# Modulated layer norm, gated recurrence, neighbourhood attention, output projection and layer norm

A Trainium2 kernel in Tile, and a series of changes to it. Each change is traced through the code, then its result is given.

The kernel handles 2048 tokens in two halves of 1024; `startup` normalises and modulates the first half into `hts`, split into a high and a low float32r part, and each projection on TensorE sums three products in PSUM. `vproj` stores attention values token by token in `nv_d`, and `part` and `window` copy them into `nw_d` as four column windows of 32, from which `Prep.v` loads a tile of four grid rows for each key block. `first_half` runs eight head pairs: `weave` mixes one pair's attention with the dense stream of the next, and some of the jobs at 32 positions prepare the second half's input in `hs`. Tile orders accesses by the order in which the code traces writes and reads, and each tag's slots pass on when the last reader of a tile is done.

## The inputs

The reference program's inputs, by name, type and shape:

~~~text
x: float32 [1, 2048, 1024]
c: float32 [1, 1024]
ada_w: float32 [1, 1024, 3072]
ada_b: float32 [1, 3072]
w_in: float32 [1, 1024, 9216]
lb_logits: float32 [2, 1, 1024]
hg_norm_g: float32 [1, 128]
rpb: float32 [1, 16, 15, 31]
w_out: float32 [1, 2048, 1024]
ln_g: float32 [1, 1024]
ln_b: float32 [1, 1024]
~~~

## The kernel

This version passes the check below. Parts that the changes do not touch are left out, as marked.

~~~python
import math
from contextlib import ExitStack, contextmanager, nullcontext
from itertools import chain
import concourse.bass as bass
import concourse.tile as tile
from concourse import mybir
from concourse.masks import make_identity
from concourse._compat import with_exitstack
F32 = mybir.dt.float32
F32R = mybir.dt.float32r
U32 = mybir.dt.uint32
AF = mybir.ActivationFunctionType
ALU = mybir.AluOpType
PSUM = bass.MemoryType.PSUM
D = 1024
SEQ = 2048
P = 128
KT = D // P
HALF = 1024
GRP = 512
NHEAD = 8
NPAIR = 8
GW = 64
BIG = -1.0e30
ECAP = 1.0e18
ALPHA = 2.0 ** 0.25
LN_EPS = 1e-5
PRI = 1500
RMS_EPS = 1e-6
KS = (0, 8, 24, 32)
WR = 4
@with_exitstack
def body(ctx: ExitStack, tc: tile.TileContext, t):
# ... lines 34 to 37 left out
    cp = ctx.enter_context(tc.tile_pool(name="cp", bufs=1))
    pp = ctx.enter_context(tc.tile_pool(name="pp", bufs=2, space=PSUM))
    main = ctx.enter_context(ExitStack())
    hp = main.enter_context(tc.tile_pool(name="hp", bufs=1))
    wp = main.enter_context(tc.tile_pool(name="wp", bufs=2))
    sh = main.enter_context(tc.tile_pool(name="sh", bufs=2))
    cur = {}
    @contextmanager
    def psum_phase(name, psb, pmap={}):
        with tc.tile_pool(name="p" + name, bufs=1, space=PSUM, reuse_waits="tile") as q:
            cur.update(psum=q, ps=psb, map=pmap)
            yield
    @contextmanager
    def phase(name, bufs, smap={}):
        with tc.tile_pool(name=name, bufs=1, reuse_waits="tile") as p:
            cur.update(pool=p, bufs=bufs, smap=smap)
            yield
    def dram(name, shape, dt=F32):
        if name in t:
            return t[name]
        return nc.dram_tensor(name, shape, dt, kind="Internal").ap()
    yq = [dram(f"yq{i}", (P, 4, SEQ)) for i in range(4)]
    yT = [yq[i // 4][:, i % 4, :] for i in range(16)]
    gate_d = dram("gate_d", (8, P))
    c_d = dram("c_d", (D,))
    hs = [dram(f"hs{k}", (P, 2, HALF)) for k in range(KT)]
    op_d = [dram(f"op{i}", (P, HALF)) for i in range(NHEAD)]
    qb_d = [dram(f"qb{i}", (P, HALF)) for i in range(NHEAD)]
    sg_d = [dram(f"sgd{i}", (P, HALF)) for i in range(NHEAD)]
    nq_d = [dram(f"nq{i}", (P, 512)) for i in range(NPAIR)]
    nk_d = [dram(f"nk{i}", (P, 768)) for i in range(NPAIR)]
    nv_d = [dram(f"nv{i}", (SEQ, 256)) for i in range(4)]
    nw_d = [dram(f"nw{i}", (4, SEQ // 2, 256)) for i in range(4)]
    emid_d = dram("emid", (NPAIR, 3, P, 960))
    ebot_d = dram("ebot", (NPAIR, 3, P, 768))
    ng_d = [dram(f"ng{i}", (P, 512)) for i in range(NPAIR)]
    nb_d = dram("nb_d", (120, 3072))
    tedge = dram("tedge", (NPAIR, 3, 16, 15, 2, 32))
    tint = dram("tint", (NPAIR, 3, 16, 22, 2, 32))
    wo_d = [dram(f"wod{i}", (2, P, 512)) for i in range(16)]
    cnt = [0]
    def nm(s):
        cnt[0] += 1
        return f"{s}_{cnt[0]}"
    def tl(tag, dt=F32, shape=None):
        if tag in cur["smap"]:
            tag = cur["smap"][tag]
            return sh.tile([P, 512], dt, tag=tag, name=nm(tag), bufs=SH[tag])
        return cur["pool"].tile([P, 512] if shape is None else shape, dt, tag=tag, name=nm(tag), bufs=cur["bufs"].get(tag, 1))
    def short(dt=F32):
        return tl("s", dt)
    def ps(tag="mx"):
        if tag == "pj":
            return pp.tile([P, 512], F32, tag=tag, name=nm("pj"))
        tag = cur["map"].get(tag, tag)
        return cur["psum"].tile([P, 512], F32, tag=tag, name=nm("ps"), bufs=cur["ps"][tag])
    act.preload_act_table_set("natural_log_exp_and_others")
    ident = cp.tile([P, P], F32, name="ident")
    make_identity(nc, ident)
    ones = cp.tile([P, P], F32R, name="ones")
    pool.memset(ones.bitcast(F32), 1.0)
    eps_ln = cp.tile([P, 1], F32, name="eps_ln")
    pool.memset(eps_ln, LN_EPS)
    eps_rms = cp.tile([P, 1], F32, name="eps_rms")
    pool.memset(eps_rms, RMS_EPS)
    adab = cp.tile([P, 24], F32, name="adab")
    adab1 = cp.tile([P, KT], F32, name="adab1")
    shift = cp.tile([P, KT], F32, name="shift")
    scale1 = cp.tile([P, KT], F32, name="scale1")
    gatec = cp.tile([P, KT], F32, name="gatec")
    mod = {}
    def pinned(ins):
        return ins if cur.get("manual") else tc.keep_in_program_order(ins)
    def paced(ins):
        mm = next(i for i in reversed(nc.cur_bb.bb.instructions) if i.engine == mybir.EngineType.PE)
        tc.add_manual_dep(ins.ins, mm.name, mybir.DependencyInfo(mybir.DependencyClass.Sync, mybir.DependencyReason.DATA), reason="paced")
        return ins
    gsum = cp.tile([P, KT], F32, name="gsum")
# ... lines 116 to 131 left out
    def rstd_of(dst, var):
        n = dst.shape[1]
        v = cp.tile([P, n], F32, tag=f"rs_v{n}", name=nm("v"), bufs=2)
        dve.tensor_scalar(v, var, 1.0, LN_EPS, op0=ALU.mult, op1=ALU.add)
        l = cp.tile([P, n], F32, tag=f"rs_l{n}", name=nm("l"), bufs=2)
# ... lines 137 to 142 left out
    def x_load(g, pre=None):
        xs = []
        for i in range(4):
            xt = [pre if pre and i == 0 else tl("x"), tl("x")]
            r0 = g * GRP + i * P
            for a in range(2):
                dma(xt[a], x[r0:r0 + P, a * 512:(a + 1) * 512])
            xs.append(xt)
        return xs
    def x_stats(xs, pin=lambda x: x):
        mv = cp.tile([P, 4, 2], F32, tag="xmv", name=nm("xmv"), bufs=2)
        for i in range(4):
            x_stat(xs[i], mv[:, i, :], pin)
        return x_rate(mv)
    def x_stat(xt, mv, pin=lambda x: x):
        st = cp.tile([P, 2, 6], F32, tag="bnst", name=nm("bnst"), bufs=4)
# ... lines 159 to 161 left out
    def x_rate(mv):
        r = cp.tile([P, 4], F32, tag="xr", name=nm("xr"), bufs=2)
        rstd_of(r, mv[:, :, 1])
        b = cp.tile([P, 4], F32, tag="xb", name=nm("xb"), bufs=2)
        dve.scalar_tensor_tensor(b, mv[:, :, 0], -1.0, r, op0=ALU.mult, op1=ALU.mult)
        return mv, r, b
    def x_scale(xs, how, a, on_act=2):
        mv, r, b = how
        for i in range(4):
            if i < on_act:
                act.activation(xs[i][a], xs[i][a], AF.Identity, scale=r[:, i:i + 1], bias=b[:, i:i + 1])
            else:
                dve.tensor_scalar(xs[i][a], xs[i][a], mv[:, i, 0:1], r[:, i:i + 1], op0=ALU.subtract, op1=ALU.mult)
    def h_piece(xs, k, hi, lo, early=False):
        pt = ps("hx")
        for i in range(4):
            pe.transpose(pt[:, i * P:(i + 1) * P], xs[i][k // 4][:, (k % 4) * P:(k % 4 + 1) * P], ident)
        tmp = short()
        act.activation(tmp, pt, AF.Identity, scale=scale1[:, k:k + 1], bias=shift[:, k:k + 1])
        if early:
            act.activation(hi, tmp, AF.Copy)
            return lambda: dve.tensor_tensor(lo, tmp, hi, op=ALU.subtract)
        dve.tensor_copy(hi, tmp)
        dve.tensor_tensor(lo, tmp, hi, op=ALU.subtract)
    hts = {}
    def h_alloc():
        for g in range(2):
            for k in range(KT):
                for s in range(2):
                    hts[g, k, s] = hp.tile([P, GRP], F32R, tag=f"h{g}_{k}_{s}", name=nm("h"))
    def load_split(src, nb, alloc=None, pri=PRI, raws=None):
        his, los = [], []
        with tc.high_priority(offset=pri):
            for i in range(nb):
                raw = raws() if raws else wp.tile([P, 512], F32, tag="wraw", name=nm("wr"), bufs=WR)
# ... lines 197 to 199 left out
                else:
                    hi = wp.tile([P, 512], F32R, tag="whi", name=nm("wh"), bufs=4)
                    lo = wp.tile([P, 512], F32R, tag="wlo", name=nm("wl"), bufs=4)
# ... lines 203 to 207 left out
    def proj_mm(pz, his, los, g, k):
        wh = his[k // 4][:, (k % 4) * P:(k % 4 + 1) * P]
        wl = los[k // 4][:, (k % 4) * P:(k % 4 + 1) * P]
        for n, (a, b) in enumerate(((wh, hts[g, k, 0]), (wh, hts[g, k, 1]), (wl, hts[g, k, 0]))):
            pe.matmul(pz, a, b, start=(k == 0 and n == 0), stop=(k == KT - 1 and n == 2))
    def vproj(src, dst, half, feed=None, w=None, t2s=(0, 1)):
        his, los = w or (feed.take(4) if feed else load_split(lambda i: src[:, i * 512:(i + 1) * 512], 4))
        for t2 in t2s:
            pzs = [ps("pj"), ps("pj")]
            for k in range(KT):
                wh, wl = (w[k // 2][:, (k % 2) * 256:(k % 2 + 1) * 256] for w in (his, los))
                for tp in range(2):
                    for i in range(2):
                        g, o = divmod(((t2 * 2 + tp) * 2 + i) * P, GRP)
                        hh, hl = (hts[g, k, s][:, o:o + P] for s in range(2))
                        for n, (a, b) in enumerate(((hh, wh), (hh, wl), (hl, wh))):
                            pe.matmul(pzs[tp][:, i * 256:(i + 1) * 256], a, b, start=(k == 0 and n == 0 and i == 0), stop=(k == KT - 1 and n == 2), skip_group_check=True)
                if k % 2:
                    if k == KT - 1:
                        for tp, pz in enumerate(pzs):
                            v = tl("vo")
                            with tc.high_priority(offset=PRI):
                                act.activation(v, pz, AF.Copy)
                                r0 = half * HALF + (t2 * 2 + tp) * 256
                                dma(dst[r0:r0 + 256].rearrange("(i p) c -> p i c", p=P), v.rearrange("p (i c) -> p i c", c=256))
                    if feed and t2:
                        feed.free(1)
                    yield k
    lbt = cp.tile([P, 16], F32, name="lbt")
    l1m = cp.tile([P, 16], F32, name="l1m")
    lg = cp.tile([P, 16], F32, name="lbl")
# ... lines 239 to 246 left out
    normg = cp.tile([P, 1], F32, name="normg")
    sfb, pdb, pd_i, msk = [], [], [0], {}
    def hgrn_init():
        p = cur["pool"]
        msk["mskd"] = p.tile([P, 3, 32], F32, tag="mskd", name="mskd")
        dma(msk["mskd"], t["mskd"])
        for i in range(2):
            b = p.tile([P, 2 * P], F32, tag=f"pdb{i}", name=f"pdb{i}")
            pool.memset(b, 0.0)
            pdb.append(b)
        for u in range(NHEAD):
            sfb.append(p.tile([P, P], F32, tag=f"sfb{u}", name=f"sfb{u}"))
    def sigmoid(e):
        dve.tensor_scalar_min(e, e, ECAP)
        act.activation(e, e, AF.Ln, bias=1.0)
        act.activation(e, e, AF.Exp, scale=-1.0)
    def rms_out(u, g, o_sb, sg, tok, lag=1):
        sq = tl("t")
        act.activation(sq, o_sb, AF.Square)
# ... lines 266 to 281 left out
    def v4(tl, b):
        return tl.rearrange("p (n c) -> p n c", c=b)
    HCOL = (("f", 2048), ("b", 3072), ("q", 0), ("i", 1024), ("g", 4096))
    KUS = 0.68
# ... lines 286 to 331 left out
    HTOT = 2 * len(HCOL) * KT * KUS
# ... lines 333 to 344 left out
    def hgrn(u, half, st, tail):
        zs, qs, sgs, vts = st["e"], st["q"], st["sg"], st["v"]
        S = {}
# ... lines 348 to 351 left out
        def rates(d, g):
            col = d * 8 + u
            e = zs[d, g]
            dve.tensor_scalar_min(e, e, ECAP)
            L = tl("g")
            act.activation(L, e, AF.Ln, bias=1.0)
            c = tl("c")
            act.activation(c, e, AF.Ln, scale=lbt[:, col:col + 1], bias=1.0)
            r = tl("g")
            act.activation(r, L, AF.Exp, scale=-1.0, bias=l1m[:, col:col + 1])
            dve.tensor_tensor(e, e, r, op=ALU.mult)
            for b in range(4):
                lo, hi = b * P, (b + 1) * P
                if d == 0:
                    sl = slice(lo, hi)
                else:
                    sl = slice(hi - 1, lo - 1 if lo else None, -1)
                dve.tensor_tensor_scan(c[:, sl], c[:, sl], L[:, sl], 0.0, op0=ALU.add, op1=ALU.subtract)
            return c, e
# ... lines 371 to 526 left out
    HSUM = 54
    def hgrn_tail(u, half, sgs, ubs, decs, qibs, os_, decb_all):
        R = None
# ... lines 530 to 535 left out
        for g in (1, 0):
            po = os_[g]
            pend = []
            for b in range(3, -1, -1):
# ... lines 540 to 549 left out
                R = rn
# ... lines 551 to 585 left out
    def bias_rows():
        rp = cp.tile([120, 62], F32, name="rp")
# ... lines 588 to 594 left out
        def put(j, i0, i1, kc0, dk, s0, ds):
            n = i1 - i0
            o = j * 1024 + i0 * 64 + kc0
            dst = bass.AP(nbt.tensor, nbt[:, o:o + 1].offset, [[nbt.ap[0][0], 120], [64 + dk, n], [32, 2], [1, 16]])
            src = bass.AP(rp.tensor, rp[:, s0:s0 + 1].offset, [list(rp.ap[0]), [ds, n], [31, 2], [1, 16]])
            pinned(dve.tensor_scalar(dst, src, 8.0, None, op0=ALU.mult))
# ... lines 601 to 606 left out
    def bias_pair(p):
        src = nb_d[p * 15:(p + 1) * 15].rearrange("r (q m) -> r q m", m=64)
        pinned(dma(tint[p].rearrange("j q r h k -> r (j q) (h k)")[7:15], src[3:11]))
        pinned(dma(tedge[p].rearrange("j q r h k -> r (j q) (h k)"), src))
    JT = (0, 1, 1, 2)
    def table_ap(tab, nrow, jt, nq, row0, n):
        base = tab[jt, 0, row0, 0, 0:1]
        return bass.AP(tab.tensor, base.offset, [[64, nq], [nrow * 64, 16], [1, n * 64]])
    def load_bias(p, j, kind):
        bt = tl("bias", shape=[P, cur["bias"], 2, 32])
        bf = bt.rearrange("p a h k -> p (a h k)")
        jt = JT[j]
        if kind == "mid":
            dma(bf, emid_d[p, jt])
        elif kind == "top":
            dma(bf[0:64, 0:11 * 64], table_ap(tint[p], 22, jt, 4, 4, 11))
            dma(bf[64:128, 0:8 * 64], table_ap(tedge[p], 15, jt, 4, 4, 8))
            pool.memset(bf[64:128, 8 * 64:11 * 64], BIG)
        else:
            dma(bf[:, 0:768], ebot_d[p, jt])
        return bt
    def flat(tab, offset, *dims):
        return bass.AP(tab.tensor, offset, [list(d) for d in dims])
    def part(p2, r0):
        for j in range(4):
            src, to = nv_d[p2][r0 * GW + KS[j], 0:1], nw_d[p2][j, r0 * 32, 0:1]
            paced(dma(flat(to, to.offset, (512, 16), (32 * 256, 8), (1, 512)), flat(src, src.offset, (512, 16), (GW * 256, 8), (1, 512))))
    def window(p2, j, half):
        src, to = nv_d[p2][half * HALF + KS[j], 0:1], nw_d[p2][j, half * (HALF // 2), 0:1]
        paced(dma(flat(to, to.offset, (32 * 256, 16), (1, 32 * 256)), flat(src, src.offset, (GW * 256, 16), (1, 32 * 256))))
    def expand():
        for _ in range(8):
            yield
        def put(dst, row, off, width, tab, jt, nrow, row0, nq, n):
            src = tab[jt, 0, row0, 0, 0:1]
            to = dst[row, off:off + 1]
            paced(dma(flat(to, to.offset, (width, 16), (16 * width, nq), (1, n * 64)), flat(src, src.offset, (nrow * 64, 16), (64, nq), (1, n * 64))))
        big = tint[0, 0, 0, 0, 0, 0:1]
        for p in range(NPAIR):
            for jt in range(3):
                to = ebot_d[p, jt, 0, 0:1]
                paced(dma(flat(to, to.offset, (768, 64), (1, 256)), flat(big, big.offset, (0, 64), (1, 256))))
                yield
                put(emid_d[p, jt], 0, 0, 960, tint[p], jt, 22, 0, 8, 15)
                put(ebot_d[p, jt], 0, 256, 768, tedge[p], jt, 15, 0, 4, 8)
                put(ebot_d[p, jt], 64, 0, 768, tint[p], jt, 22, 4, 4, 12)
                yield
    pbuf, pb_i = [], [0]
    def natten_init(n, half):
        pbuf.clear()
        cur["bias"] = (11, 15)[half]
        for i in range(n):
            b = tl("pbuf" if i < 5 else "px")
            pool.memset(b[:, 352:512], 0.0)
            pbuf.append(b)
        keysets.clear()
        for i in range(2 - half):
            keysets.append({z: tl(f"{z}{i}", F32R, [P, (12, 28)[half] * GW]) for z in ("KA", "KB", "KL")})
    NCOL = (("q", 5120), ("k", 6144), ("g", 8192))
    NCOL0 = (("k", 6144), ("q", 5120), ("g", 8192))
    def evac(pt):
        raw = tl("raw")
        with tc.high_priority(offset=PRI):
            act.activation(raw, pt, AF.Copy)
        return raw
    class Feed:
        def __init__(self, cts):
            self.cts, self.raws, self.tiles = cts, [], []
        def load(self, n):
            while len(self.raws) < min(n, len(self.cts)):
                wv = t["w_in"][self.cts[len(self.raws)]]
                with tc.high_priority(offset=PRI):
                    self.raws.append([])
                    for i in range(2):
                        raw = wp.tile([P, 512], F32, tag="wraw", name=nm("wr"), bufs=WR)
                        dma(raw, wv[:, i * 512:(i + 1) * 512])
                        self.raws[-1].append(raw)
        def split(self, n):
            self.load(n)
            while len(self.tiles) < min(n, len(self.cts)):
                self.tiles.append(([], []))
                for raw in self.raws[len(self.tiles) - 1]:
                    hi = wp.tile([P, 512], F32R, tag="whi", name=nm("wh"), bufs=4)
                    lo = wp.tile([P, 512], F32R, tag="wlo", name=nm("wl"), bufs=4)
# ... lines 691 to 694 left out
    class Chunks:
        def __init__(self, srcs):
            self.srcs, self.raws, self.tiles, self.taken, self.due = srcs, [], [], 0, []
            self.load(WR)
        def load(self, n):
            while len(self.raws) < min(n, len(self.srcs)):
                with tc.high_priority(offset=PRI):
                    raw = wp.tile([P, 512], F32, tag="wraw", name=nm("wr"), bufs=WR)
                    dma(raw, self.srcs[len(self.raws)])
                    self.raws.append(raw)
        def split(self):
# ... lines 706 to 709 left out
            hi = wp.tile([P, 512], F32R, tag="whi", name=nm("wh"), bufs=4)
            lo = wp.tile([P, 512], F32R, tag="wlo", name=nm("wl"), bufs=4)
# ... lines 712 to 715 left out
        def free(self, lag=2):
            self.due.append(lag)
        def tick(self):
            self.due = [n - 1 for n in self.due]
            while self.due and self.due[0] <= 0:
                self.due.pop(0)
                self.split()
        def take(self, n):
            self.taken += n
            return Part(self, self.taken - n, 0), Part(self, self.taken - n, 1)
    class Part:
        def __init__(self, feed, at, s):
            self.feed, self.at, self.s = feed, at, s
        def __getitem__(self, i):
            return self.feed.tiles[self.at + i][self.s]
    def first_srcs():
        r = []
        for u in range(1, 8):
            if u % 2 == 0:
                r += [t["w_v"][u // 2][:, i * 512:(i + 1) * 512] for i in range(4)]
            r += [t["w_in"][c // P + u][:, i * 512:(i + 1) * 512] for _, c in NCOL0 for i in range(2)]
        return r + [t["w_in"][c // P][:, i * 512:(i + 1) * 512] for _, c in HCOL for i in range(2)]
    def first_stream(st, feed):
        if st.p % 2 == 0:
            for i, _ in enumerate(vproj(t["w_v"][st.p // 2], nv_d[st.p // 2], 0, feed)):
                feed.tick()
                yield 2.9
                if i in (3, 7):
                    part(st.p // 2, 0 if i == 3 else 8)
        todo = []
        for n, c in NCOL0:
            his, los = feed.take(2)
            for g in range(2):
                pz = ps("pj")
                for k in range(KT):
                    proj_mm(pz, his, los, g, k)
                    if k == KT - 1:
                        st.raws[n][g] = evac(pz)
                        todo = [(n, g)]
                    if g == 1 and k % 4 == 3:
                        feed.free()
                    feed.tick()
                    if k == 1 and todo:
                        st.piece(*todo.pop())
                    yield KUS
        st.piece(*todo.pop())
# ... lines 762 to 785 left out
    NLEN = 2 * len(NCOL) * KT * KUS
    VLEN = 8 * 2.9
# ... lines 788 to 791 left out
    TILE = ((0, 11), (4, 15), (12, 15), (20, 12))
    KIND = ("top", "mid", "mid", "bot")
    KBASE = (0, 4)
    KPIECE = (((0, 8, 0, 0), (8, 12, 1, 0)), ((0, 8, "k0", 0), (8, 12, "k1", 0), (12, 16, 0, 0), (16, 20, 0, 256), (20, 28, 1, 0)))
    keysets = []
    mirrors = []
    class Prep:
        def __init__(self, p, half, raws):
            self.p, self.half, self.raws = p, half, raws
            self.Q, self.V, self.sg, self.bias, self.bk = {}, {}, {}, {}, {}
# ... lines 802 to 806 left out
        def src(self, n, R):
            if self.half == 0:
                return self.raws[n][0]
            return self.bk[n] if R == 1 else self.raws[n][R - 2]
        def pin(self, raw):
            return pinned if self.half and self.p == 0 or any(raw is z for z in self.bk.values()) else lambda ins: ins
        def q(self, R):
# ... lines 814 to 819 left out
            pin(act.activation(bv[64:128], rv[64:128], AF.Copy))
            dve.tensor_tensor(av[64:128], rv[0:64], av[0:64], op=ALU.subtract)
            dve.tensor_tensor(bv[0:64], rv[64:128], bv[64:128], op=ALU.subtract)
            self.Q[R] = (a, b)
        def k(self, i):
            a, b, src, off = KPIECE[self.half][i]
            n = (b - a) * GW
            raw = self.bk[src] if src in self.bk else self.raws["k"][src]
            pin, raw = self.pin(raw), raw[:, off:off + n]
            o = slice(a * GW, b * GW)
            top, bot = slice(0, 64), slice(64, 128)
            keys = keysets[self.p % len(keysets)]
            for z, x, y in (("KA", top, bot), ("KB", bot, top)):
                z = keys[z]
                pin(act.activation(z[x, o], raw[x], AF.Copy))
                mirrors.append(dma(z[y, o].bitcast(F32), z[x, o].bitcast(F32)))
                dve.tensor_tensor(keys["KL"][x, o], raw[x], z[x, o], op=ALU.subtract)
        def v(self, c):
            vt = tl("V2" if c > 4 else "V")
            src = nw_d[self.p // 2][0, (KBASE[self.half] + c * 4) * 32, self.p % 2 * P:self.p % 2 * P + 1]
            dma(vt.rearrange("p (j d) -> p j d", j=4), flat(src, src.offset, (256, P), (SEQ // 2 * 256, 4), (1, P)))
            self.V[c] = vt
        def gate(self, R):
            raw = self.src("g", R)
            sg = tl("sg")
            self.pin(raw)(act.activation(sg, raw, AF.Exp, scale=-1.0))
            sigmoid(sg)
            dve.tensor_tensor(sg, raw, sg, op=ALU.mult)
            self.sg[R] = sg
        def piece(self, n, g):
            if n == "k":
                self.k(g)
                dma(nk_d[self.p][:, 256:768] if g else nk_d[self.p][:, 0:256], self.raws[n][g] if g else self.raws[n][g][:, 256:512])
            elif g:
                dma({"q": nq_d, "g": ng_d}[n][self.p], self.raws[n][g])
            elif n == "q":
                self.q(0)
            else:
                self.gate(0)
        def table(self, kind, j):
            key = kind, JT[j]
            if key not in self.bias:
                self.bias[key] = load_bias(self.p, j, kind)
            return self.bias[key]
    class Natten:
        def __init__(self, st):
# ... lines 866 to 874 left out
            def kv(z, j):
                return keys[z].rearrange("p (r c) -> p r c", c=GW)[:, k0 - self.r_base:k0 - self.r_base + nr, KS[j]:KS[j] + 32]
# ... lines 877 to 888 left out
        def softmax(self, nr, bt, scs):
            nk = nr * 32
            out, mxs = [], []
            def shifted(hh):
                s, sc = pbuf[pb_i[0] % len(pbuf)], scs[hh]
                pb_i[0] += 1
                mx = cp.tile([P, 3], F32, tag="mx", name=nm("mx"), bufs=6)
# ... lines 896 to 899 left out
            def powers(hh):
                s, mx = out[hh], mxs[hh]
                act.activation(s[:, 0:nk], s[:, 0:nk], AF.Exp, scale=-1.0, bias=mx[:, 0:1], accum_out=mx[:, 1:2])
# ... lines 903 to 955 left out
    def prep_now(st):
        return {0: [(st.k, 3), (st.k, 4)], 1: [(st.q, 3), (st.gate, 2)], 2: [(st.v, 5), (st.v, 6)], 4: [(st.gate, 3), (st.table, "bot", 0)],
                6: [(st.table, "bot", 1)], 7: [(st.table, "bot", 3)]}
# ... lines 959 to 962 left out
    def first_next(st):
        return {0: [(st.v, 0)], 1: [(st.table, "top", 0), (st.v, 1)], 2: [(st.v, 2)], 3: [(st.table, "top", 1)]}
# ... lines 965 to 971 left out
        def tasks(i):
            for f, *a in extra.get(i, []) + now.get(i, []) + later.get(i, []):
                f(*a)
# ... lines 975 to 1010 left out
    SH = {"e": 8, "q": 4, "vt": 4, "gt": 2, "sg": 4, "bk": 4}
    HPS = ({"tr": 1, "pu": 1, "pa": 1, "pb": 1, "po": 2}, {"ss": "po", "pc": "po"})
    SPS = ({"sc": 2, "pt": 2, "po": 2}, {"hx": "pt"})
    NPS0 = ({"sp": 4, "po": 1, "hx": 1}, {"sc": "sp", "pt": "sp"})
    NPS = ({"sp": 4, "po": 2}, {"sc": "sp", "pt": "sp"})
    HB = {"c": 3, "qi0": 1, "qi1": 2, "v": 2, "pm": 1, "ub": 1, "Sf": 5, "Sb": 5, "pd": 1, "dec": 4, "decb": 1, "dsuf": 1, "g": 3, "ei": 1, "de": 2, "ke": 1, "kx": 1, "qx": 1, "x": 4, "t": 2, "cl": 3, "rh": 1, "rl": 1}
    SB_ = {"cb": 1, "ada": 6, "x": 8, "nb": 1}
    NB0 = {"V": 6, "pbuf": 4, "pt": 4, "yv": 1, "bias": 3, "x": 8, "s": 3}
    NB1 = {"V": 6, "pbuf": 5, "pt": 4, "yv": 1, "bias": 3, "Q": 6}
    SMS = {"bk": "bk", "vo": "vt", "raw": "e", "s": "sg", "w1": "q", "w2": "vt", "w2l": "gt"}
    SM0 = {"raw": "e", "Q": "q", "sg": "sg", "e": "e", "q": "q", "vo": "vt", "gt": "gt"}
    SMH = {"e": "e", "q": "q", "vo": "vt", "gt": "gt", "sg": "sg", "raw": "e", "bk": "bk"}
    SM1 = {"px": "gt", "raw": "e", "sg": "sg", "vo": "vt", "bk": "bk", "V2": "q", "wr": "vt"}
    def startup():
        xs = [[tl("x", shape=[P, D]) for _ in range(4)] for _ in range(2)]
        mv = [cp.tile([P, 4, 2], F32, tag="xmv", name=nm("xmv"), bufs=2) for _ in range(2)]
        how = [None, None]
        mod["c"] = tl("cb", shape=[P, D])
        scratch = tl("nb", shape=[P, 3072])
        spread, junk = scratch[:, 0:D], scratch[:, D:2 * D]
        KQG = (1, 0, 2)
        wraw = [[tl("raw"), tl("raw")] for _ in NCOL]
# ... lines 1033 to 1035 left out
        def x_get(g, *tiles):
            for i in tiles:
                r0 = g * GRP + i * P
                dma(xs[g][i], x[r0:r0 + P, :])
        def ada_get(*js):
            for j in js:
                mod["w", j] = tl("ada", shape=[P, D])
                dma(mod["w", j], t["ada_w"][j])
        def w_get(a, *blocks):
            for i in blocks:
                dma(wraw[i][a], t["w_in"][NCOL[i][1] // P][:, a * 512:(a + 1) * 512])
        def v_get(i):
            vraw[i] = wp.tile([P, 512], F32, tag="wraw", name=nm("wr"), bufs=WR)
            dma(vraw[i], t["w_v"][0][:, i * 512:(i + 1) * 512])
        def w_high(i, a):
            if i:
                ws[i][0][a], ws[i][1][a] = tl(f"w{i}", F32R), tl("w2l" if i == 2 else "w1", F32R)
            else:
                if a == 0:
                    for z in range(2):
                        ws[i][0][z] = wp.tile([P, 512], F32R, tag="whi", name=nm("wh"), bufs=4)
                        ws[i][1][z] = wp.tile([P, 512], F32R, tag="wlo", name=nm("wl"), bufs=4)
            act.activation(ws[i][0][a], wraw[i][a], AF.Copy)
        def w_low(i, a):
            dve.tensor_tensor(ws[i][1][a], wraw[i][a], ws[i][0][a], op=ALU.subtract)
        def v_high(i):
            if i < 2:
                vw[0][i] = wp.tile([P, 512], F32R, tag="whi", name=nm("wh"), bufs=4)
                vw[1][i] = wp.tile([P, 512], F32R, tag="wlo", name=nm("wl"), bufs=4)
            else:
                vw[0][i], vw[1][i] = tl("bk", F32R), tl("bk", F32R)
            act.activation(vw[0][i], vraw[i], AF.Copy)
        def v_low(i):
            dve.tensor_tensor(vw[1][i], vraw[i], vw[0][i], op=ALU.subtract)
        def mod_half(j, k):
            dst, bias = (scale1, adab1) if j else (shift, adab)
            w, c = mod["w", 8 * j + k], slice(k, k + 1)
            dve.tensor_tensor_reduce(w, w, mod["c"], scale=1.0, scalar=bias[:, c], op0=ALU.mult, op1=ALU.add, accum_out=dst[:, c])
        def stat_dve(g, i):
            x_stat((xs[g][i][:, 0:512], xs[g][i][:, 512:D]), mv[g][:, i, :])
        def stat_act(g, i):
            s = cp.tile([P, 3], F32, tag="xsum", name=nm("xsum"), bufs=3)
# ... lines 1078 to 1082 left out
        def rate(g):
            r = cp.tile([P, 4], F32, tag="xr", name=nm("xr"), bufs=2)
            v = cp.tile([P, 4], F32, tag="rs_v4", name=nm("v"), bufs=2)
            l = cp.tile([P, 4], F32, tag="rs_l4", name=nm("l"), bufs=2)
# ... lines 1087 to 1093 left out
            b = cp.tile([P, 4], F32, tag="xb", name=nm("xb"), bufs=2)
            dve.scalar_tensor_tensor(b, mv[g][:, :, 0], -1.0, r, op0=ALU.mult, op1=ALU.mult)
            how[g] = r, b
        def scale_act(g, lo, hi, tiles=(0, 1, 2, 3)):
            r, b = how[g]
            for i in tiles:
                z = xs[g][i][:, lo:hi]
                act.activation(z, z, AF.Identity, scale=r[:, i:i + 1], bias=b[:, i:i + 1])
        def scale_dve(g, lo, hi, tiles):
            for i in tiles:
                z = xs[g][i][:, lo:hi]
                dve.tensor_scalar(z, z, mv[g][:, i, 0:1], how[g][0][:, i:i + 1], op0=ALU.subtract, op1=ALU.mult)
        def turn_x(g, k):
            pt = ps("hx")
            for i in range(4):
                pe.transpose(pt[:, i * P:(i + 1) * P], xs[g][i][:, k * P:(k + 1) * P], ident)
            return pt
        tmps = {}
        def high(g, k, pt):
            tmps[g, k] = short()
            act.activation(hts[g, k, 0], pt, AF.Identity, scale=scale1[:, k:k + 1], bias=shift[:, k:k + 1])
            act.activation(tmps[g, k], pt, AF.Identity, scale=scale1[:, k:k + 1], bias=shift[:, k:k + 1])
        def low(g, k):
            dve.tensor_tensor(hts[g, k, 1], tmps[g, k], hts[g, k, 0], op=ALU.subtract)
        def dense(acc, g, k, whole=False):
            order = [(n, i) for i in (2, 1, 0) for n in range(3)] if whole else [(n, i) for n in range(3) for i in KQG]
            for n, i in order:
                s, z = ((0, 0), (1, 0), (0, 1))[n]
                pe.matmul(acc[i], ws[i][s][k // 4][:, (k % 4) * P:(k % 4 + 1) * P], hts[g, k, z], start=(k == 0 and n == 0), stop=(k == KT - 1 and n == 2))
        def values(pzs, k):
            vh, vl = (w[k // 2][:, (k % 2) * 256:(k % 2 + 1) * 256] for w in vw)
            hh, hl = hts[0, k, 0], hts[0, k, 1]
            for part in (((hh, vh), (hh, vl)), ((hl, vh),)):
                for o in range(4):
                    for a, w in part:
                        pe.matmul(pzs[o // 2][:, o % 2 * 256:(o % 2 + 1) * 256], a[:, o * P:(o + 1) * P], w,
                                  start=(k == 0 and o % 2 == 0 and w is vh and a is hh), stop=(k == KT - 1 and a is hl), skip_group_check=True)
        cs = [cp.tile([P, KT], F32, name=f"cs{i}") for i in range(2)]
# ... lines 1132 to 1159 left out
        def keep_busy(n):
            for i in range(n):
                pe.transpose(warm[:, 0:P], ident, ident)
# ... lines 1163 to 1179 left out
        w_high(2, 0)
        act.activation(tmp0, pt, AF.Identity, scale=scale1[:, 0:1], bias=shift[:, 0:1])
        tmps[0, 0] = tmp0
        w_low(0, 0)
# ... lines 1184 to 1186 left out
        mod_half(1, 1)
        scale_act(0, P, 2 * P)
        v_high(0)
        v_low(0)
        def asks():
            dma(c_d.rearrange("(p k) -> p k", k=KT), cs[1])
            got["feed"] = Chunks(first_srcs())
            got["rp"] = bias_rows()
            bias_fill()
            dma(lg, t["lb_logits"])
            dma(normg, t["hg_norm_g"])
        def tables():
            bias_tables(got["rp"])
            bias_pair(0)
        got = {}
        loads = {0: [(w_get, 1, 1, 0, 2), (v_get, 2), (ada_get, 3, 11)], 1: [(ada_get, 4, 12), (x_get, 1, 0, 1)], 2: [(ada_get, 5, 13), (v_get, 3), (ada_get, 6, 14)],
                 3: [(x_get, 1, 2, 3), (ada_get, 7, 15)]}
        first = {1: [(scale_act, 0, 2 * P, 4 * P)], 7: [(scale_act, 1, 0, P, (0, 1)), (scale_dve, 1, 0, P, (2, 3))]}
        last = {1: [(v_high, 1), (v_low, 1), (scale_act, 0, 512, D, (0, 1))],
                2: [(scale_act, 0, 512, D, (2, 3)), (w_high, 1, 1), (w_low, 1, 1)],
                3: [(w_high, 0, 1), (w_low, 0, 1), (w_high, 2, 1), (w_low, 2, 1), (v_high, 2), (v_low, 2), (stat_act, 1, 0)],
                4: [(stat_act, 1, 1)], 5: [(v_high, 3), (v_low, 3), (stat_act, 1, 2)], 6: [(stat_dve, 1, 3), (rate, 1)]}
        def run(jobs):
            for f, *a in jobs:
                f(*a)
        acc, pzs = {1: ps("pj"), 0: ps("pj"), 2: ps("sc")}, [ps("po"), ps("po")]
        for k in range(KT):
            run(loads.get(k, []))
            run(first.get(k, []))
            dense(acc, 0, k)
            if k < KT - 1:
                pt = turn_x(0, k + 1)
                high(0, k + 1, pt)
                if k + 2 < KT:
                    mod_half(0, k + 2)
# ... lines 1222 to 1225 left out
                values(pzs, k)
        pt = turn_x(1, 0)
        rows["k"][0] = evac(acc[1])
        high(1, 0, pt)
        scale_act(1, P, 2 * P, (0, 1))
        scale_dve(1, P, 2 * P, (2, 3))
        for i, n in ((2, "g"), (0, "q")):
            rows[n][0] = tl("raw")
            dve.tensor_copy(rows[n][0], acc[i])
        low(1, 0)
        values(pzs, KT - 1)
        acc = {1: ps("sc"), 0: ps("sc"), 2: ps("pj")}
        for k in range(KT):
            if k < KT - 1:
                pt = turn_x(1, k + 1)
                high(1, k + 1, pt)
                low(1, k + 1)
            if k == 0:
                scale_act(1, 2 * P, 512)
                scale_dve(1, 512, D, (0, 1, 2, 3))
                for tp in range(2):
                    v = tl("vo")
                    if tp:
                        act.activation(v, pzs[tp], AF.Copy)
                    else:
                        dve.tensor_copy(v, pzs[tp])
                    dma(nv_d[0][tp * 256:(tp + 1) * 256].rearrange("(i p) c -> p i c", p=P), v.rearrange("p (i c) -> p i c", c=256))
                asks()
                part(0, 0)
            if k == 3:
                tables()
            dense(acc, 1, k, k == KT - 1)
        for i, n in ((2, "g"), (1, "k"), (0, "q")):
            rows[n][1] = evac(acc[i])
        return rows, got["feed"], vw
    def first_half(raws, feed, vw):
        st = Prep(0, 0, raws)
        for n, _ in NCOL0:
            for g in range(2):
                st.piece(n, g)
        for _ in range(2):
            feed.free(0)
        feed.tick()
        for j in (0, 1, 3):
            st.table("top", j)
        for k in vproj(None, nv_d[0], 0, None, vw, (1,)):
            if k < 4:
                feed.free(1)
            feed.tick()
        part(0, 8)
        for c in range(3):
            st.v(c)
        pipe, xs = [], {}
        def rows(g):
            xs[g] = x_load(2 + g)
        how = {}
        def stats(g):
            how[g] = x_stats(xs[g], pinned)
        def scale(g, a):
            x_scale(xs[g], how[g], a)
        def piece(g, k):
            a, b = short(F32R), short(F32R)
            h_piece(xs[g], k, a, b)
            dma(hs[k][:, 0, g * GRP:(g + 1) * GRP], a.bitcast(F32))
            dma(hs[k][:, 1, g * GRP:(g + 1) * GRP], b.bitcast(F32))
        slots = {i: [] for i in range(32)}
        slots[0].append((bias_pair, 1))
        for m in range(8):
            slots[1 + m].append((gate_load, m))
            slots[3 + m].append((gate_sum, m))
        slots[5].append((lower_bounds,))
        for g, i in ((0, 10), (1, 21)):
            slots[i].append((rows, g))
            slots[i + 1].append((stats, g))
            slots[i + 2].append((scale, g, 0))
            slots[i + 3].append((scale, g, 1))
            for k in range(KT):
                slots[i + 3 + k].append((piece, g, k))
        for u in range(2, 8):
            slots[4 * u - 6].append((bias_pair, u))
        for w in range(8):
            extra = {i: slots[4 * w + i] for i in range(4)}
            if w < 7:
                nxt = Prep(w + 1, 0, {n: [None, None] for n, _ in NCOL})
                dense, total, steps = first_stream(nxt, feed), NLEN + (0 if w % 2 == 0 else VLEN), 8
            else:
                nxt, dense, total, steps = None, hgrn_dense(0, 0, feed=feed), HTOT, 9
            r = weave(natten_woven(st, nxt, pipe, extra, w == 7), dense, total, steps)[1]
            st = nxt
        return r
    def border_dense(dense):
        yield from vstream(0)
        for i, s in enumerate(dense):
            yield s
            if i % 12 == 5:
                window(0, i // 12, 1)
        yield from vstream(1)
    BTOT = NLEN + 2 * VLEN
    def drain(gen):
        while True:
            try:
                next(gen)
            except StopIteration as e:
                return e.value
    def weave(mix, dense, total, steps, last=0, lead=0.0):
        got, done, cum = [], [0.0], 0.0
        def upto(x):
# ... lines 1333 to 1360 left out
    def reload(g):
        for k in range(KT):
            for s in range(2):
                hts[g, k, s] = hp.tile([P, GRP], F32R, tag=f"h{g}_{k}_{s}", name=nm("h"))
# ... lines 1365 to 1394 left out
    def wo_get(n, *ks):
        for k in ks:
            wo[k, n] = [hp.tile([P, GRP], F32R, tag=f"h{n}_{k}_{s}", name=nm("wo")) for s in range(2)]
            for s in range(2):
                in_turn(wo[k, n][s].bitcast(F32), wo_d[2 * k + n][s])
    def y_raw(tt, q, alloc=None, put=dma):
        raw = alloc() if alloc else wp.tile([P, 512], F32, tag="wraw", name=nm("yr"), bufs=WR)
        put(raw.rearrange("p (a b) -> p a b", b=P), yq[q][:, :, tt * P:(tt + 1) * P])
        return raw
    def y_load(tt, q, alloc=None):
# ... lines 1405 to 1407 left out
        else:
            hi = wp.tile([P, 512], F32R, tag="whi", name=nm("yh"), bufs=4)
            lo = wp.tile([P, 512], F32R, tag="wlo", name=nm("yl"), bufs=4)
# ... lines 1411 to 1418 left out
    def y_split(*tts, alloc=None):
        for tt in tts:
            for q in range(2):
                if alloc:
                    hi, lo = (tl(z, F32R) for z in alloc)
                else:
                    hi = wp.tile([P, 512], F32R, tag="whi", name=nm("yh"), bufs=4)
                    lo = wp.tile([P, 512], F32R, tag="wlo", name=nm("yl"), bufs=4)
                tc.keep_in_program_order(act.activation(hi, yraws[tt, q], AF.Copy))
                dve.tensor_tensor(lo, yraws[tt, q], hi, op=ALU.subtract)
                yhl[tt, q] = hi, lo
    def y_mm(pz, n, q, yhl, i, first, last):
        kk = slice(i * P, (i + 1) * P)
        yh, yl = yhl
# ... lines 1433 to 1470 left out
    def out_fin(tt, pz, lng, lnb, gt):
        tk = slice(tt * P, (tt + 1) * P)
        xt = [tl("xt"), tl("xt")]
        st = cp.tile([P, 2, 6], F32, tag="bnst", name=nm("bnst"), bufs=4)
# ... lines 1475 to 1485 left out
        mv = cp.tile([P, 2], F32, tag="bnmv", name=nm("bnmv"), bufs=4)
        dve.bn_aggr(mv, st)
        r = cp.tile([P, 1], F32, tag="bnr", name=nm("bnr"), bufs=4)
# ... lines 1489 to 1494 left out
    NE = 4
    LU = 6
    LP = 0
# ... lines 1498 to 1538 left out
    OB = {"xt": 6}
    SMO = {"raw": "e", "yl": "e", "lnc": "sg", "lnd": "gt", "tmp": "vt", "wr": "q"}
    with psum_phase("wo", {"mx": 6}), phase("wo", OB, SMO):
# ... lines 1542 to 1550 left out
        for src, tag in ((t["ln_g"], "lnc"), (t["ln_b"], "lnc"), (gate_row, "lnd")):
            cst.append([tl(tag), tl(tag)])
            for i in range(2):
                dma(cst[-1][i], src[:, i * 512:(i + 1) * 512].to_broadcast([P, 512]))
        for tt in (NE, NE + 1):
            out_part(tt, pzs[tt], 2, 4, 0, 4)
            out_fin(tt, pzs[tt], *cst)
        for tt in range(NE):
            pz = [ps("mx"), ps("mx")]
            out_part(tt, pz, 2, 4, 2, 4)
            out_fin(tt, pz, *cst)
        for tt in range(NE + 2, 16):
            pz = [ps("mx"), ps("mx")]
            if tt < 15:
                out_part(tt, pz, 0, 4, 0, 4)
# ... lines 1566 to 1568 left out
def _arrays(inp):
    import numpy as np
    f = {k: np.asarray(v) for k, v in inp.items()}
    a = {}
    a["x"] = f["x"].reshape(SEQ, D)
    a["c"] = f["c"].reshape(P, KT)
    a["ada_w"] = f["ada_w"].reshape(D, 24, P).transpose(1, 2, 0)
    a["ada_b"] = f["ada_b"].reshape(24, P).T
    a["ada_p"] = f["ada_w"].reshape(P, KT, 24, P)[:, :, (0, 8), :].transpose(2, 0, 1, 3).reshape(2, P, D)
    a["w_in"] = f["w_in"].reshape(KT, P, 72, P).transpose(2, 1, 0, 3).reshape(72, P, D)
    for n, c in (("w_i", 1024), ("w_v", 7168)):
        a[n] = f["w_in"].reshape(KT, P, 9216)[:, :, c:c + 1024].reshape(KT, P, 4, 256).transpose(2, 1, 0, 3).reshape(4, P, 2048)
    a["lb_logits"] = f["lb_logits"].reshape(16, P).T
    a["hg_norm_g"] = f["hg_norm_g"].reshape(P, 1)
    a["rpb"] = f["rpb"].reshape(2, 120, 31)
    a["w_out"] = f["w_out"].reshape(2 * D, D)
    a["ln_g"] = f["ln_g"].reshape(1, D)
    a["ln_b"] = f["ln_b"].reshape(1, D)
    i, j = np.arange(P)[:, None] % 32, np.arange(32)[None, :]
    off, low, fw = i // 16 != j // 16, i < 16, i <= j
    a["mskd"] = np.stack([off, ~off & np.where(low, i >= j, fw), ~off & np.where(low, fw, i >= j)], 1).astype(np.float32)
    return {k: np.ascontiguousarray(v) for k, v in a.items()}
def kernel(**inputs):
# ... lines 1592 to 1595 left out
    for name, a in _arrays(inputs).items():
        arrays[f"in_{name}"] = a
        t[name] = nc.dram_tensor(f"in_{name}", a.shape, mybir.dt.from_np(a.dtype), kind="ExternalInput").ap()
    t["out"] = nc.dram_tensor("out_0", (SEQ, D), F32, kind="ExternalOutput").ap()
# ... lines 1600 to 1604 left out
~~~

## The check

Each version is built for the chip and then run in the instruction-level simulator with its race detector on. The run must end, and the outputs must be finite and agree with the reference within bounds. A version can fail by a data race (a PSUM bank conflict among them), a semaphore race, a deadlock, NaN or inf, wrong values, a read of memory that it has not written, or a refusal by the build. The simulator fills memory that was never written with NaN and refuses most reads of bytes that still belong to an earlier tile. Tile gives a tile its slot at its first write; tiles of one tag take their slots in the order in which the code first writes them, while other ready work may be reordered; a deadlock over slots is found when the kernel is built.

## Change 1, to the kernel above

~~~diff
--- before.py
+++ after.py
@@ -60,6 +60,7 @@
     yT = [yq[i // 4][:, i % 4, :] for i in range(16)]
     gate_d = dram("gate_d", (8, P))
     c_d = dram("c_d", (D,))
+    stat_d = [dram(f"stat{g}", (2 * GRP,)) for g in range(2)]
     hs = [dram(f"hs{k}", (P, 2, HALF)) for k in range(KT)]
     op_d = [dram(f"op{i}", (P, HALF)) for i in range(NHEAD)]
     qb_d = [dram(f"qb{i}", (P, HALF)) for i in range(NHEAD)]
@@ -1015,7 +1016,7 @@
     NPS = ({"sp": 4, "po": 2}, {"sc": "sp", "pt": "sp"})
     HB = {"c": 3, "qi0": 1, "qi1": 2, "v": 2, "pm": 1, "ub": 1, "Sf": 5, "Sb": 5, "pd": 1, "dec": 4, "decb": 1, "dsuf": 1, "g": 3, "ei": 1, "de": 2, "ke": 1, "kx": 1, "qx": 1, "x": 4, "t": 2, "cl": 3, "rh": 1, "rl": 1}
     SB_ = {"cb": 1, "ada": 6, "x": 8, "nb": 1}
-    NB0 = {"V": 6, "pbuf": 4, "pt": 4, "yv": 1, "bias": 3, "x": 8, "s": 3}
+    NB0 = {"V": 6, "pbuf": 4, "pt": 4, "yv": 1, "bias": 3, "x": 6, "xb": 2, "s": 3}
     NB1 = {"V": 6, "pbuf": 5, "pt": 4, "yv": 1, "bias": 3, "Q": 6}
     SMS = {"bk": "bk", "vo": "vt", "raw": "e", "s": "sg", "w1": "q", "w2": "vt", "w2l": "gt"}
     SM0 = {"raw": "e", "Q": "q", "sg": "sg", "e": "e", "q": "q", "vo": "vt", "gt": "gt"}
@@ -1201,7 +1202,7 @@
         got = {}
         loads = {0: [(w_get, 1, 1, 0, 2), (v_get, 2), (ada_get, 3, 11)], 1: [(ada_get, 4, 12), (x_get, 1, 0, 1)], 2: [(ada_get, 5, 13), (v_get, 3), (ada_get, 6, 14)],
                  3: [(x_get, 1, 2, 3), (ada_get, 7, 15)]}
-        first = {1: [(scale_act, 0, 2 * P, 4 * P)], 7: [(scale_act, 1, 0, P, (0, 1)), (scale_dve, 1, 0, P, (2, 3))]}
+        first = {1: [(scale_act, 0, 2 * P, 4 * P)], 7: [(scale_act, 1, 0, P)]}
         last = {1: [(v_high, 1), (v_low, 1), (scale_act, 0, 512, D, (0, 1))],
                 2: [(scale_act, 0, 512, D, (2, 3)), (w_high, 1, 1), (w_low, 1, 1)],
                 3: [(w_high, 0, 1), (w_low, 0, 1), (w_high, 2, 1), (w_low, 2, 1), (v_high, 2), (v_low, 2), (stat_act, 1, 0)],
@@ -1278,14 +1279,24 @@
         pipe, xs = [], {}
         def rows(g):
             xs[g] = x_load(2 + g)
-        how = {}
+        spread = {}
         def stats(g):
-            how[g] = x_stats(xs[g], pinned)
-        def scale(g, a):
-            x_scale(xs[g], how[g], a)
+            mv, r, _ = x_stats(xs[g], pinned)
+            mr = cp.tile([P, 2, 4], F32, tag="mr", name=nm("mr"), bufs=2)
+            dve.tensor_copy(mr[:, 0, :], mv[:, :, 0])
+            dve.tensor_copy(mr[:, 1, :], r)
+            dma(stat_d[g].rearrange("(s i p) -> p (s i)", p=P, i=4), mr.rearrange("p s i -> p (s i)"))
+        def rates(g):
+            spread[g] = [tl("xb"), tl("xb")]
+            for s in range(2):
+                dma(spread[g][s], stat_d[g][s * GRP:(s + 1) * GRP].rearrange("(o n) -> o n", o=1).to_broadcast([P, GRP]))
         def piece(g, k):
-            a, b = short(F32R), short(F32R)
-            h_piece(xs[g], k, a, b)
+            z, a, b = tl("x"), short(F32R), short(F32R)
+            paced(dma(z, t["x_t"][k][:, g * GRP:(g + 1) * GRP]))
+            dve.tensor_tensor(z, z, spread[g][0], op=ALU.subtract)
+            dve.scalar_tensor_tensor(z, z, scale1[:, k:k + 1], spread[g][1], op0=ALU.mult, op1=ALU.mult)
+            act.activation(a, z, AF.Identity, bias=shift[:, k:k + 1])
+            dve.scalar_tensor_tensor(b, z, shift[:, k:k + 1], a, op0=ALU.add, op1=ALU.subtract)
             dma(hs[k][:, 0, g * GRP:(g + 1) * GRP], a.bitcast(F32))
             dma(hs[k][:, 1, g * GRP:(g + 1) * GRP], b.bitcast(F32))
         slots = {i: [] for i in range(32)}
@@ -1297,8 +1308,7 @@
         for g, i in ((0, 10), (1, 21)):
             slots[i].append((rows, g))
             slots[i + 1].append((stats, g))
-            slots[i + 2].append((scale, g, 0))
-            slots[i + 3].append((scale, g, 1))
+            slots[i + 2].append((rates, g))
             for k in range(KT):
                 slots[i + 3 + k].append((piece, g, k))
         for u in range(2, 8):
@@ -1571,6 +1581,7 @@
     f = {k: np.asarray(v) for k, v in inp.items()}
     a = {}
     a["x"] = f["x"].reshape(SEQ, D)
+    a["x_t"] = f["x"].reshape(SEQ, D)[HALF:].T.reshape(KT, P, HALF)
     a["c"] = f["c"].reshape(P, KT)
     a["ada_w"] = f["ada_w"].reshape(D, 24, P).transpose(1, 2, 0)
     a["ada_b"] = f["ada_b"].reshape(24, P).T
~~~

The change builds the second half's `hs` pieces from a transposed input `x_t`, with row statistics spread through `stat_d`, and gives one startup scaling wholly to `scale_act`. Two things are to be checked: whether the six "x" slots come free in the order in which `x_load` and `piece` first write them, and whether each column of `spread` holds the statistics of the matching `x_t` token.

`x_load(2 + g)` writes eight "x" tiles into six slots, two tiles for each of four pairs. `x_stats` hands pair i alone to `x_stat(xs[i], mv[:, i, :], pin)`, and the diff removes the later readers, `x_scale` and `h_piece`. Tiles seven and eight therefore wait for pair 0's statistics, which need tiles one and two only. Each `piece` then takes one "x" tile; its readers wait for `spread`, which needs the eight loads and no further "x" slot. Group 0's pieces end at position 20 and group 1's `rates` stands at 23, so two "xb" slots serve both groups. No wait closes on itself.

The store puts `mr[p, s, i]` at index s * 512 + i * 128 + p of `stat_d[g]`. Column n = i * 128 + p of `spread[g][s]` thus belongs to row (2 + g) * 512 + n. Column g * 512 + n of `x_t[k]` is row 1024 + g * 512 + n, the same token.

In `startup`, `scale_act(1, 0, P)` covers tiles 0 to 3 by default, the same columns as the two calls it replaces.

Verdict: it passes the check.

Result: the version passed the check.

## Change 2, to the kernel above

~~~diff
--- before.py
+++ after.py
@@ -836,8 +836,15 @@
                 dve.tensor_tensor(keys["KL"][x, o], raw[x], z[x, o], op=ALU.subtract)
         def v(self, c):
             vt = tl("V2" if c > 4 else "V")
-            src = nw_d[self.p // 2][0, (KBASE[self.half] + c * 4) * 32, self.p % 2 * P:self.p % 2 * P + 1]
-            dma(vt.rearrange("p (j d) -> p j d", j=4), flat(src, src.offset, (256, P), (SEQ // 2 * 256, 4), (1, P)))
+            if self.half:
+                src = nw_d[self.p // 2][0, (KBASE[1] + c * 4) * 32, self.p % 2 * P:self.p % 2 * P + 1]
+                dma(vt.rearrange("p (j d) -> p j d", j=4), flat(src, src.offset, (256, P), (SEQ // 2 * 256, 4), (1, P)))
+                self.V[c] = vt
+                return
+            tok = (KBASE[self.half] + c * 4) * GW
+            for j in range(4):
+                src = nv_d[self.p // 2][tok + KS[j], self.p % 2 * P:self.p % 2 * P + 1]
+                dma(vt[:, j * P:(j + 1) * P], bass.AP(src.tensor, src.offset, [[GW * 256, 4], [256, 32], [1, P]]))
             self.V[c] = vt
         def gate(self, R):
             raw = self.src("g", R)
~~~

The change makes `Prep.v` load first-half values straight from `nv_d` with four DMAs, while the second half still reads `nw_d`. Two things are to be checked: whether each new source pattern names the same tokens and columns, in the same partition order, as the `nw_d` window it replaces, and whether every `nv_d` row it reads is written by an earlier DMA that the load waits for.

`part` and `window` make row r * 32 + x of `nw_d[p2][j]` a copy of token r * 64 + KS[j] + x. The old load put row c * 128 + q of window j on partition q, with q = r * 32 + x and r from 0 to 3. The new source steps `GW * 256` four times and 256 thirty-two times from token `tok + KS[j]`, so it walks the same 128 tokens with r outside x. The column start `self.p % 2 * P` is kept. The four DMAs fill columns 0 to 511 of `vt`.

For block c = 2 the highest token is 11 * 64 + 32 + 31 = 767, inside the first half. For pair 0, `startup` stores tokens 0 to 511 and `vproj` with `(1,)` stores 512 to 1023, both ahead of `st.v(c)`; pair 1 reads the same tensor. For later pairs the diff moves no call. The passing kernel's `v` read what `part` had written, so `part` stands earlier in the code, and `part` itself reads these `nv_d` rows after their stores. Each load therefore has an earlier writer to wait for.

Verdict: it passes the check.

Result: the version passed the check.

## Change 3, on top of change 1

~~~diff
--- before.py
+++ after.py
@@ -1202,7 +1202,7 @@
         got = {}
         loads = {0: [(w_get, 1, 1, 0, 2), (v_get, 2), (ada_get, 3, 11)], 1: [(ada_get, 4, 12), (x_get, 1, 0, 1)], 2: [(ada_get, 5, 13), (v_get, 3), (ada_get, 6, 14)],
                  3: [(x_get, 1, 2, 3), (ada_get, 7, 15)]}
-        first = {1: [(scale_act, 0, 2 * P, 4 * P)], 7: [(scale_act, 1, 0, P)]}
+        first = {1: [(scale_act, 0, 2 * P, 4 * P)], 7: [(scale_act, 1, 0, P, (0, 1)), (scale_dve, 1, 0, P, (2, 3))]}
         last = {1: [(v_high, 1), (v_low, 1), (scale_act, 0, 512, D, (0, 1))],
                 2: [(scale_act, 0, 512, D, (2, 3)), (w_high, 1, 1), (w_low, 1, 1)],
                 3: [(w_high, 0, 1), (w_low, 0, 1), (w_high, 2, 1), (w_low, 2, 1), (v_high, 2), (v_low, 2), (stat_act, 1, 0)],
@@ -1235,7 +1235,7 @@
             dve.tensor_copy(rows[n][0], acc[i])
         low(1, 0)
         values(pzs, KT - 1)
-        acc = {1: ps("sc"), 0: ps("sc"), 2: ps("pj")}
+        acc = {1: ps("sc"), 0: ps("pj"), 2: ps("pj")}
         for k in range(KT):
             if k < KT - 1:
                 pt = turn_x(1, k + 1)
@@ -1252,11 +1252,10 @@
                         dve.tensor_copy(v, pzs[tp])
                     dma(nv_d[0][tp * 256:(tp + 1) * 256].rearrange("(i p) c -> p i c", p=P), v.rearrange("p (i c) -> p i c", c=256))
                 asks()
-                part(0, 0)
             if k == 3:
                 tables()
-            dense(acc, 1, k, k == KT - 1)
-        for i, n in ((2, "g"), (1, "k"), (0, "q")):
+            dense(acc, 1, k)
+        for i, n in ((1, "k"), (0, "q"), (2, "g")):
             rows[n][1] = evac(acc[i])
         return rows, got["feed"], vw
     def first_half(raws, feed, vw):
~~~

The change moves one startup accumulator from "sc" to "pj", reorders the final evacuations and matmuls, splits a scaling between two engines, and drops `part(0, 0)`. Two things are to be checked: whether the "pj" and "sc" slots come free in the order in which `dense` first writes them, and whether every `nw_d[0]` row that `Prep.v` reads in the first half has been written.

`pp` has two "pj" slots and `SPS` gives "sc" two. The first accumulators hold "pj" for 1 and 0 and "sc" for 2. `evac(acc[1])` and the two `dve.tensor_copy` calls read only group 0's sums and stand before the second `dense`. Accumulator 1 then needs one "sc" slot and accumulators 0 and 2 need the two "pj" slots, all of which come free without any new matmul. The split scaling still covers tiles 0 to 3, and the evacuations go to separate tiles.

`part(p2, r0)` writes eight grid rows, which are 256 rows of `nw_d[p2]` for each j, from r0 * 32. The call left for pair 0 is `part(0, 8)`, rows 256 to 511. `first_stream` calls `part` only for `st.p` 2, 4 and 6, so into `nw_d[1]` to `nw_d[3]`, and `window(0, i // 12, 1)` starts at row 512.

In `first_half`, `st.v(0)` reads rows 0 to 127 of `nw_d[0]` for all four j. No DMA writes them first, so there is nothing to wait for, and the whole value tile is NaN.

Verdict: it produces NaN or inf.

Result: the version produced NaN or inf.

~~~text
NonfiniteError: nw0 has 65536 nan elements, 100%
~~~

## Change 4, on top of change 1

~~~diff
--- before.py
+++ after.py
@@ -1202,11 +1202,11 @@
         got = {}
         loads = {0: [(w_get, 1, 1, 0, 2), (v_get, 2), (ada_get, 3, 11)], 1: [(ada_get, 4, 12), (x_get, 1, 0, 1)], 2: [(ada_get, 5, 13), (v_get, 3), (ada_get, 6, 14)],
                  3: [(x_get, 1, 2, 3), (ada_get, 7, 15)]}
-        first = {1: [(scale_act, 0, 2 * P, 4 * P)], 7: [(scale_act, 1, 0, P)]}
+        first = {1: [(scale_act, 0, 2 * P, 4 * P)], 7: [(scale_act, 1, 0, P, (0, 1)), (scale_dve, 1, 0, P, (2, 3))]}
         last = {1: [(v_high, 1), (v_low, 1), (scale_act, 0, 512, D, (0, 1))],
                 2: [(scale_act, 0, 512, D, (2, 3)), (w_high, 1, 1), (w_low, 1, 1)],
                 3: [(w_high, 0, 1), (w_low, 0, 1), (w_high, 2, 1), (w_low, 2, 1), (v_high, 2), (v_low, 2), (stat_act, 1, 0)],
-                4: [(stat_act, 1, 1)], 5: [(v_high, 3), (v_low, 3), (stat_act, 1, 2)], 6: [(stat_dve, 1, 3), (rate, 1)]}
+                4: [(stat_act, 1, 1)], 5: [(v_high, 3), (v_low, 3), (stat_dve, 1, 2)], 6: [(stat_dve, 1, 3), (rate, 1)]}
         def run(jobs):
             for f, *a in jobs:
                 f(*a)
@@ -1230,7 +1230,7 @@
         high(1, 0, pt)
         scale_act(1, P, 2 * P, (0, 1))
         scale_dve(1, P, 2 * P, (2, 3))
-        for i, n in ((2, "g"), (0, "q")):
+        for i, n in ((0, "q"), (2, "g")):
             rows[n][0] = tl("raw")
             dve.tensor_copy(rows[n][0], acc[i])
         low(1, 0)
~~~

The change splits one startup scaling between two engines, computes one tile's statistics with `stat_dve` instead of `stat_act`, and copies the "q" accumulator before the "g" one. Two things are to be checked: whether `mv[1][:, 2, :]` holds its statistics in the form that `rate` reads, and whether the "raw" slots and the accumulators' PSUM slots come free in the new order of first writes.

`stat_dve(1, 2)` calls `x_stat` with `mv[1][:, 2, :]`. That function leaves mean and variance in columns 0 and 1: `x_rate` uses `mv[:, :, 0]` as the mean and hands `mv[:, :, 1]` to `rstd_of` as `var`. `rate` keeps `r`, `v` and `l` as [P, 4] tiles, takes `mv[g][:, :, 0]` of all four tiles in one instruction, and already gets tile 3 from `stat_dve`. Tile 2's slice is thus in the form read. It is listed at 5, `rate` at 6, and the two scalings at 7 cover tiles 0 to 3 once.

"raw" maps to "e" with eight slots. Six `wraw` tiles, the "k" row and the two copies make nine first writes. The last splits of `wraw` are listed at 3, so the ninth write has a slot whichever copy is ninth. `acc[0]` holds "pj" and `acc[2]` holds "sc". With two slots each, the second of the next "sc" tiles needs the "g" copy, and the next "pj" tile needs `evac(acc[1])` or the "q" copy. Each copy reads only finished sums of group 0, so neither order of copies closes a circle.

Verdict: it passes the check.

Result: the version passed the check.

## Change 5, on top of change 2

~~~diff
--- before.py
+++ after.py
@@ -60,6 +60,7 @@
     yT = [yq[i // 4][:, i % 4, :] for i in range(16)]
     gate_d = dram("gate_d", (8, P))
     c_d = dram("c_d", (D,))
+    stat_d = [dram(f"stat{g}", (2 * GRP,)) for g in range(2)]
     hs = [dram(f"hs{k}", (P, 2, HALF)) for k in range(KT)]
     op_d = [dram(f"op{i}", (P, HALF)) for i in range(NHEAD)]
     qb_d = [dram(f"qb{i}", (P, HALF)) for i in range(NHEAD)]
@@ -627,10 +628,6 @@
         return bt
     def flat(tab, offset, *dims):
         return bass.AP(tab.tensor, offset, [list(d) for d in dims])
-    def part(p2, r0):
-        for j in range(4):
-            src, to = nv_d[p2][r0 * GW + KS[j], 0:1], nw_d[p2][j, r0 * 32, 0:1]
-            paced(dma(flat(to, to.offset, (512, 16), (32 * 256, 8), (1, 512)), flat(src, src.offset, (512, 16), (GW * 256, 8), (1, 512))))
     def window(p2, j, half):
         src, to = nv_d[p2][half * HALF + KS[j], 0:1], nw_d[p2][j, half * (HALF // 2), 0:1]
         paced(dma(flat(to, to.offset, (32 * 256, 16), (1, 32 * 256)), flat(src, src.offset, (GW * 256, 16), (1, 32 * 256))))
@@ -641,12 +638,14 @@
             src = tab[jt, 0, row0, 0, 0:1]
             to = dst[row, off:off + 1]
             paced(dma(flat(to, to.offset, (width, 16), (16 * width, nq), (1, n * 64)), flat(src, src.offset, (nrow * 64, 16), (64, nq), (1, n * 64))))
-        big = tint[0, 0, 0, 0, 0, 0:1]
+        to, big = ebot_d[0, 0, 0, 0:1], tint[0, 0, 0, 0, 0, 0:1]
+        paced(dma(flat(to, to.offset, (768, 64), (P * 768, NPAIR * 3), (1, 256)), flat(big, big.offset, (0, 64), (0, NPAIR * 3), (1, 256))))
         for p in range(NPAIR):
+            if p % 2 == 0:
+                for j in range(4):
+                    window(p // 2, j, 0)
+                    yield
             for jt in range(3):
-                to = ebot_d[p, jt, 0, 0:1]
-                paced(dma(flat(to, to.offset, (768, 64), (1, 256)), flat(big, big.offset, (0, 64), (1, 256))))
-                yield
                 put(emid_d[p, jt], 0, 0, 960, tint[p], jt, 22, 0, 8, 15)
                 put(ebot_d[p, jt], 0, 256, 768, tedge[p], jt, 15, 0, 4, 8)
                 put(ebot_d[p, jt], 64, 0, 768, tint[p], jt, 22, 4, 4, 12)
@@ -737,11 +736,9 @@
         return r + [t["w_in"][c // P][:, i * 512:(i + 1) * 512] for _, c in HCOL for i in range(2)]
     def first_stream(st, feed):
         if st.p % 2 == 0:
-            for i, _ in enumerate(vproj(t["w_v"][st.p // 2], nv_d[st.p // 2], 0, feed)):
+            for _ in vproj(t["w_v"][st.p // 2], nv_d[st.p // 2], 0, feed):
                 feed.tick()
                 yield 2.9
-                if i in (3, 7):
-                    part(st.p // 2, 0 if i == 3 else 8)
         todo = []
         for n, c in NCOL0:
             his, los = feed.take(2)
@@ -1022,7 +1019,7 @@
     NPS = ({"sp": 4, "po": 2}, {"sc": "sp", "pt": "sp"})
     HB = {"c": 3, "qi0": 1, "qi1": 2, "v": 2, "pm": 1, "ub": 1, "Sf": 5, "Sb": 5, "pd": 1, "dec": 4, "decb": 1, "dsuf": 1, "g": 3, "ei": 1, "de": 2, "ke": 1, "kx": 1, "qx": 1, "x": 4, "t": 2, "cl": 3, "rh": 1, "rl": 1}
     SB_ = {"cb": 1, "ada": 6, "x": 8, "nb": 1}
-    NB0 = {"V": 6, "pbuf": 4, "pt": 4, "yv": 1, "bias": 3, "x": 8, "s": 3}
+    NB0 = {"V": 6, "pbuf": 4, "pt": 4, "yv": 1, "bias": 3, "x": 6, "xb": 2, "s": 3}
     NB1 = {"V": 6, "pbuf": 5, "pt": 4, "yv": 1, "bias": 3, "Q": 6}
     SMS = {"bk": "bk", "vo": "vt", "raw": "e", "s": "sg", "w1": "q", "w2": "vt", "w2l": "gt"}
     SM0 = {"raw": "e", "Q": "q", "sg": "sg", "e": "e", "q": "q", "vo": "vt", "gt": "gt"}
@@ -1241,7 +1238,7 @@
             dve.tensor_copy(rows[n][0], acc[i])
         low(1, 0)
         values(pzs, KT - 1)
-        acc = {1: ps("sc"), 0: ps("sc"), 2: ps("pj")}
+        acc = {1: ps("sc"), 0: ps("pj"), 2: ps("pj")}
         for k in range(KT):
             if k < KT - 1:
                 pt = turn_x(1, k + 1)
@@ -1258,11 +1255,10 @@
                         dve.tensor_copy(v, pzs[tp])
                     dma(nv_d[0][tp * 256:(tp + 1) * 256].rearrange("(i p) c -> p i c", p=P), v.rearrange("p (i c) -> p i c", c=256))
                 asks()
-                part(0, 0)
             if k == 3:
                 tables()
-            dense(acc, 1, k, k == KT - 1)
-        for i, n in ((2, "g"), (1, "k"), (0, "q")):
+            dense(acc, 1, k)
+        for i, n in ((1, "k"), (0, "q"), (2, "g")):
             rows[n][1] = evac(acc[i])
         return rows, got["feed"], vw
     def first_half(raws, feed, vw):
@@ -1279,7 +1275,6 @@
             if k < 4:
                 feed.free(1)
             feed.tick()
-        part(0, 8)
         for c in range(3):
             st.v(c)
         pipe, xs = [], {}
~~~

The change removes `part`, fills first-half `nw_d` through `window` in `expand`, merges the `ebot_d` fills, declares `stat_d`, resizes "x", adds an "xb" entry, and rearranges startup accumulators. Two things are to be checked: whether `expand` writes the first-half `nw_d` rows before any `Prep.v` reads them, and whether six "x" slots let `x_load` write its eight tiles before `h_piece` releases any.

`window(p // 2, j, 0)` copies sixteen grid rows for one j, and `expand` now makes 4 * 4 = 16 such calls, the rows that `part` used to fill. In the version it starts from, `Prep.v` reads `nw_d` only under `if self.half:`, and first-half loads read `nv_d`. No load of the first half can therefore meet an `nw_d` row that `expand` has yet to write. Second-half loads start at grid row 4 and do read such rows, but the next point settles the outcome before any load runs.

`x_load` writes eight "x" tiles in code order, `xs[0]` to `xs[3]`, two each, and `NB0` now gives that tag six slots. Pairs 0 to 2 take all six, so `xs[3][0]` waits for a slot. The last readers of the six are the transposes in `h_piece`. These follow `x_scale`, which needs `r` from `x_rate(mv)`. That needs `mv[:, 3, :]`, which `x_stat` computes from `xs[3]`, the pair still waiting.

The circle is closed: six slots held, a seventh tile needed before any is released. The "xb" entry does not help, since no printed `tl` call asks for that tag and the "xb" tiles of `x_rate` and `rate` come from `cp`; `stat_d` has no reader. The build finds the deadlock over slots.

Verdict: it deadlocks.

Result: the version deadlocked.

~~~text
DeadlockException: Deadlock detected!
Tile x_442_2440 (needed by I-2442, InstDMACopy from kernel.py::150) is waiting for a slot of tag 'x' of pool 'n0' (bufs=6); all of that tag's slots are held by x_436_2428, x_437_2429, x_438_2432, x_439_2433, x_440_2436, x_441_2437.
Tile wr_532_3009 (needed by I-3010, InstDMACopy from kernel.py::702) is waiting for a slot of tag 'wraw' of pool 'wp' (bufs=4); all of that tag's slots are held by wr_490_2749, wr_503_2816, wr_506_2846, wr_511_2882.
Tile V_598_3365 (needed by I-3366, InstDMACopy from kernel.py::844) is waiting for a slot of tag 'V' of pool 'n0' (bufs=6); all of that tag's slots are held by V_399_2227, V_416_2317, V_444_2446, V_492_2759, V_518_2927, V_546_3096.
If the tiles on a line above must be live at the same time, raise bufs= for their tag or give some of them another tag.
[cut]
~~~
